# A change to a kernel

A Trainium2 kernel in Tile. Each change is traced through the code before it is run; then its result is given, and at the end why.

## The inputs

From the reference program:

~~~python
D_MODEL = 1024
BATCH = 1
SEQ = 128
DEPTH = 2
DEC_BATCH = 1
DEC_SEQ = 512
PAST_LEN = 128
GRID_W = 64
N_MIXERS = 2
N_ATTN_LAYERS = (DEPTH + 1) // 2
N_REC_LAYERS = DEPTH // 2
N_HEADS = 16
N_KV_HEADS = 4
HEAD_DIM = D_MODEL // N_HEADS
AXIS_DIM = HEAD_DIM // 2
ATTN_WIDTH = N_HEADS * HEAD_DIM
KV_WIDTH = N_KV_HEADS * HEAD_DIM
Q_BLOCK = 128
ROPE_THETA = 10000.0
REC_EXPAND = 128
N_REC_HEADS = D_MODEL // REC_EXPAND
REC_DK = REC_EXPAND
REC_DV = D_MODEL // N_REC_HEADS
REC_KEY_WIDTH = N_REC_HEADS * REC_DK
REC_VAL_WIDTH = N_REC_HEADS * REC_DV
CHUNK = 16
NORM_EPS = 1e-6
LN_EPS = 1e-5
DEEPNORM_ALPHA = (2.0 * DEPTH) ** 0.25
DEEPNORM_BETA = (8.0 * DEPTH) ** -0.25
kernel_name = "hybrid_gqa_hgrn2_diffusion_step"
_drawn_inputs = setup_inputs
def setup_inputs(seed: int = 0) -> dict:
    key = jax.random.key(seed)
    ks = jax.random.split(key, 20)
    f32 = jnp.float32
    attn_in_w = 2 * ATTN_WIDTH + 2 * KV_WIDTH
    rec_in_w = 3 * REC_KEY_WIDTH + 2 * REC_VAL_WIDTH
    return {
        'x_prompt': jax.random.normal(ks[0], (BATCH, SEQ, D_MODEL), f32),
        'x_sample': jax.random.normal(ks[1], (DEC_BATCH, DEC_SEQ, D_MODEL), f32),
        'cache_k': jax.random.normal(ks[2], (DEC_BATCH, N_ATTN_LAYERS, PAST_LEN, N_KV_HEADS, HEAD_DIM), f32),
        'cache_v': jax.random.normal(ks[3], (DEC_BATCH, N_ATTN_LAYERS, PAST_LEN, N_KV_HEADS, HEAD_DIM), f32),
        'state_rec': 0.5 * jax.random.normal(ks[4], (DEC_BATCH, N_REC_LAYERS, 2, N_REC_HEADS, REC_DK, REC_DV), f32),
        'c': jax.random.normal(ks[5], (DEC_BATCH, D_MODEL), f32),
        'c_ctx': jax.random.normal(ks[6], (D_MODEL,), f32),
        'ada_w': 0.3 * D_MODEL ** -0.5 * jax.random.normal(ks[7], (DEPTH, D_MODEL, 3 * D_MODEL), f32),
        'ada_b': 0.02 * jax.random.normal(ks[8], (DEPTH, 3 * D_MODEL), f32),
        'attn_w_in': D_MODEL ** -0.5 * jax.random.normal(ks[9], (N_ATTN_LAYERS, D_MODEL, attn_in_w), f32),
        'attn_q_gain': 1.0 + 0.05 * jax.random.normal(ks[10], (N_ATTN_LAYERS, HEAD_DIM), f32),
        'attn_k_gain': 1.0 + 0.05 * jax.random.normal(ks[11], (N_ATTN_LAYERS, HEAD_DIM), f32),
        'attn_w_out': DEEPNORM_BETA * ATTN_WIDTH ** -0.5 * jax.random.normal(ks[12], (N_ATTN_LAYERS, ATTN_WIDTH, D_MODEL), f32),
        'rec_w_in': D_MODEL ** -0.5 * jax.random.normal(ks[13], (N_REC_LAYERS, D_MODEL, rec_in_w), f32),
        'rec_lower_bounds': 0.1 * jax.random.normal(ks[14], (DEPTH, 2, REC_KEY_WIDTH), f32),
        'rec_norm_gain': 1.0 + 0.05 * jax.random.normal(ks[15], (N_REC_LAYERS, REC_DV), f32),
        'rec_w_out': DEEPNORM_BETA * REC_VAL_WIDTH ** -0.5 * jax.random.normal(ks[16], (N_REC_LAYERS, REC_VAL_WIDTH, D_MODEL), f32),
        'ln_gain': 1.0 + 0.05 * jax.random.normal(ks[17], (DEPTH, D_MODEL), f32),
        'ln_bias': 0.02 * jax.random.normal(ks[18], (DEPTH, D_MODEL), f32),
    }
def setup_inputs(seed=0):
    import zlib
    import numpy as np
    out = dict(_drawn_inputs(seed))
    spreads = {}
    factors = {'cache_k': 8.0,
     'cache_v': 8.0,
     'state_rec': 8.0,
     'attn_q_gain': 8.0,
     'attn_w_out': 5.79,
     'rec_norm_gain': 28.04}
    for name, (base, spread) in spreads.items():
        noise = np.random.default_rng([zlib.crc32(name.encode()), seed]).standard_normal(out[name].shape)
        drawn = base * np.exp(spread * noise) if base else spread * noise
        out[name] = jnp.asarray(drawn.astype(out[name].dtype))
    for name, factor in factors.items():
        out[name] = (out[name] * factor).astype(out[name].dtype)
    return out
~~~

## The kernel

This version passes the check below. Parts that the changes do not touch are left out, as marked.

~~~python
import math
from collections import deque
from contextlib import ExitStack
import numpy as np
import concourse.bass as bass
import concourse.tile as tile
from concourse import mybir
from concourse._compat import with_exitstack
F32 = mybir.dt.float32
F32R = mybir.dt.float32r
U8 = mybir.dt.uint8
AF = mybir.ActivationFunctionType
ALU = mybir.AluOpType
AX = mybir.AxisListType
P = 128
D = 1024
KT = D // P
TS = 4
TT = 5
NT = TT * P
CW = 256
NH = 16
NKV = 4
HD = 64
# ... lines 25 to 27 left out
NORM_EPS = 1e-6
LN_EPS = 1e-5
ALPHA = 4.0 ** 0.25
HALVES = ((0, 320), (320, 640))
RAW_AHEAD = 2
LEAD = (1, 1)
RAW_START = 8
EARLY = 2
D_SCALE = 2
D_OUTS = 2
SIDE_T = 2.2
SIDE_B = 0.62
D_GLA = 6.0
D_LEV = 2.3
D_KT = 2.0
D_ST = 3.0
# ... lines 44 to 48 left out
class Side:
    def __init__(self, *items):
        self.items = list(items)
    def step(self):
        while self.items:
# ... lines 54 to 56 left out
            try:
                next(self.items[0][1])
                return True
            except StopIteration:
                self.items.pop(0)
# ... lines 62 to 65 left out
    def finish(self):
        while self.step():
            pass
def weave(main, side, ratio):
    acc = 0.0
    for _ in main:
        acc += ratio
        while acc >= 1.0:
            acc -= 1.0
            side.step()
class Lane:
    def __init__(self):
        self.t, self.due, self.gens = 0.0, 0.0, deque()
    def add(self, gen):
        self.gens.append([gen, self.t])
    def step(self):
        gen, start = self.gens[0]
        gap = next(gen, None)
        if gap is None:
            self.gens.popleft()
            self.due = self.t
        elif start is None:
# ... lines 88 to 95 left out
    def finish(self, left=0):
        while len(self.gens) > left:
            self.step()
def drain(gen):
    for _ in gen:
        pass
@with_exitstack
def hybrid_step(ctx: ExitStack, tc: tile.TileContext, a: dict, o: dict):
    nc = tc.nc
    PSUM = bass.MemoryType.PSUM
    def pool(name, bufs, **kw):
        return tc.tile_pool(name=name, bufs=bufs, **kw)
    const = ctx.enter_context(pool("const", 1))
    tiny = ctx.enter_context(pool("tiny", 4))
# ... lines 110 to 131 stand in the diff
    nc.scalar.dma_start(small, a["small"])
    ident, sel = small[:, :P], small[:, P:P + 2]
    cond = small[:, 130:146].rearrange("p (k s) -> p k s", k=KT)
    adab = small[:, 146:]
    sil = const.tile([P, KT, 32], F32, name="sil")
# ... lines 137 to 139 left out
    nc.vector.tensor_copy(identr, ident)
# ... lines 141 to 145 left out
    def rsqrt(out, in_, scale, eps, op=ALU.mult):
        n = in_.shape[-1]
        t = tiny.tile([P, NKV * TT], F32, tag="rs", name="rs_t")
        nc.vector.tensor_scalar(t[:, :n], in_, scale, eps, op, ALU.add)
# ... lines 150 to 152 left out
    pin, pass_on = tc.keep_in_program_order, lambda ins: ins
    def pump():
        while order:
# ... lines 156 to 159 left out
            if src[0] == "x":
                c = slice(src[1] * CW, (src[1] + 1) * CW)
                pin(nc.sync.dma_start(xt[:, :TS, c], a["xs"][:, c].rearrange("(t p) d -> p t d", p=P)))
                pin(nc.sync.dma_start(xt[:, TS, c], a["xp"][:, c]))
# ... lines 164 to 168 left out
            (pass_on if src[0][:3] == "rec" else pin)(nc.sync.dma_start(raw, piece(src)))
            ahead.append((src, raw))
# ... lines 171 to 175 left out
    def split_piece(hi, lo, src, lo_eng=None, after=()):
# ... lines 177 to 179 left out
        with ExitStack() as st:
            for ins in after:
                st.enter_context(tc.issue_after(ins))
            nc.scalar.copy(hi, raw)
            (lo_eng or nc.gpsimd).tensor_tensor(lo, raw, hi.bitcast(F32), ALU.subtract)
# ... lines 185 to 192 left out
    class Weights:
        def __init__(self, name, c, engs=None, after=()):
            self.h, self.l = [], []
            for i in range(2):
                hi = wtile([P, 1024], F32R, tag="whi", name="whi")
                lo = wtile([P, 1024], F32R, tag="wlo", name="wlo")
                split_piece(hi, lo, (name, c, i), engs and engs[i], after)
                self.h.append(hi[:].rearrange("p (k n) -> p k n", k=4))
                self.l.append(lo[:].rearrange("p (k n) -> p k n", k=4))
        def hi(self, k):
            return self.h[k // 4][:, k % 4, :]
        def lo(self, k):
# ... lines 205 to 210 left out
    rowp = ctx.enter_context(pool("rowp", 2))
# ... lines 212 to 219 left out
        for part in range(2):
# ... lines 221 to 228 left out
        ps = bank1("adaps2")
# ... lines 230 to 233 left out
    def ada_row(ps):
        row = rowp.tile([P, CW], F32, tag="row", name="row")
# ... lines 236 to 242 left out
        ps = bank1("adaps2")
# ... lines 244 to 251 left out
    def ada_gen(sups):
        for sup in sups:
            acc = rowp.tile([P, CW], F32, tag="row", name="acc")
            nc.gpsimd.dma_start(acc, a["ada_bias"][sup])
            for i in range(4):
                ps = bank1("adaps")
                ada_mms(ps, sup, i)
                nc.vector.tensor_tensor(acc, acc, ps[:, :CW], ALU.add)
# ... lines 260 to 265 left out
    def feat_mms(ps, w, mt, j, hhi, hlo):
        c, t = slice(mt * P, (mt + 1) * P), slice(*HALVES[j])
        for k in range(KT):
            nc.tensor.matmul(ps[:, :320], w.hi(k)[:, c], hhi[:, k, t], start=(k == 0), stop=False)
            nc.tensor.matmul(ps[:, :320], w.hi(k)[:, c], hlo[:, k, t], start=False, stop=False)
            nc.tensor.matmul(ps[:, :320], w.lo(k)[:, c], hhi[:, k, t], start=False, stop=(k == KT - 1))
    def tok_gen(out, w, tt, hhi, hlo):
        t = slice(tt * P, (tt + 1) * P)
        for k in range(KT):
            nc.tensor.matmul(out, hhi[:, k, t], w.hi(k), start=(k == 0), stop=False)
            nc.tensor.matmul(out, hhi[:, k, t], w.lo(k), start=False, stop=False)
            nc.tensor.matmul(out, hlo[:, k, t], w.hi(k), start=False, stop=(k == KT - 1))
# ... lines 278 to 292 left out
    for c4 in range(4):
        lead = [("ada_m", part * KT + 2 * c4, 0) for part in range(2)]
        order.append(("x", c4))
        order.extend(lead)
        order.append(("attn_kv", 0, c4))
        order.extend(("ada_m", part * KT + 2 * c4 + 1, 0) for part in range(2))
        if c4 == 1:
            order.append(("rope",))
# ... lines 301 to 312 left out
    left = ctx.enter_context(ExitStack())
    right = ctx.enter_context(ExitStack())
    def lpool(name, bufs):
        return left.enter_context(pool(name, bufs))
    def rpool(name, bufs):
        return right.enter_context(pool(name, bufs, side="right"))
    hp = lpool("hp", 1)
    hhi = hp.tile([P, KT, NT], F32R, tag="hhi", name="hhi")
    hlo = hp.tile([P, KT, NT], F32R, tag="hlo", name="hlo")
# ... lines 322 to 327 left out
    qg = qtab.tile([P, HD], F32, name="qg")
    r0 = ExitStack()
    raw0 = r0.enter_context(pool("raw0", RAW_START, side="right"))
    pq = ExitStack()
    prep = pq.enter_context(pool("prep", 1))
# ... lines 333 to 339 stand in the diff
    def bank_any(name):
        if not pop:
            return bank1(name)[:]
        n = spin[0] % 6
        spin[0] += 1
        if n < 2:
            return bank2(name)[:, 0, :]
        return pop[0].tile([P, 512], F32, tag="po", name=name)[:] if n == 2 else bank1(name)[:]
    rtab = wa.enter_context(pool("rtab", 1))
    wpa = wa.enter_context(pool("wpa", 2))
# ... lines 350 to 353 left out
    with pool("xin", 1) as xin:
        scale1 = view(adab, KT, [[3 * KT, 2], [1, KT]])
        nc.gpsimd.tensor_scalar(scale1, scale1, 1.0, 1.0, ALU.add, ALU.mult)
        rope = xin.tile([P, 2, TS, HD], F32, name="rope")
        def rope_loads():
            pin(nc.sync.dma_start(rope, a["rope"]))
            for g, nm in ((qg, "q_gain"), (kg, "k_gain")):
                pin(nc.sync.dma_start(g, a[nm].to_broadcast((P, HD))))
        h32 = xin.tile([P, KT, NT], F32, name="h32")
        def flip(c4):
            for n, (tt0, m) in enumerate(UNITS):
                ps = bank1("xps")[:, :2 * m * P].rearrange("p (f n) -> p f n", f=2)
                for f in range(2):
                    ft = 2 * c4 + f
                    for i in range(m):
                        nc.tensor.transpose(ps[:, f, i * P:(i + 1) * P], xt[:, tt0 + i, ft * P:(ft + 1) * P], ident)
                dst = h32[:, 2 * c4:2 * c4 + 2, tt0 * P:(tt0 + m) * P]
                (nc.vector.tensor_copy, nc.scalar.copy)[n % 2](dst, ps)
        def modulate(ft):
            h = h32[:, ft, :]
            for s, c in enumerate((slice(0, 512), slice(512, NT))):
                nc.vector.tensor_scalar(h[:, c], h[:, c], shsc[0][:, 1, ft, s:s + 1], shsc[0][:, 0, ft, s:s + 1],
                                        ALU.mult, ALU.add)
            nc.scalar.copy(hhi[:, ft, :], h)
            nc.vector.tensor_tensor(hlo[:, ft, :], h, hhi[:, ft, :].bitcast(F32), ALU.subtract)
# ... lines 379 to 381 left out
        def kv_split(i):
            hi = wtile([P, 1024], F32R, tag="whi", name="kvhi")
            lo = wtile([P, 1024], F32R, tag="wlo", name="kvlo")
            split_piece(hi, lo, ("attn_kv", 0, i), LEAD_LO[i % 2])
            wkv.append((hi, lo))
        def kv_mms(ft):
            hi, lo = (w[:, ft % 2 * 512:(ft % 2 + 1) * 512] for w in wkv[ft // 2])
            for tt in range(TT):
                t = slice(tt * P, (tt + 1) * P)
                nc.tensor.matmul(acc[tt], hhi[:, ft, t], hi, start=(ft == 0), stop=False)
                nc.tensor.matmul(acc[tt], hhi[:, ft, t], lo, start=False, stop=False)
                nc.tensor.matmul(acc[tt], hlo[:, ft, t], hi, start=False, stop=(ft == KT - 1))
        for ft in range(KT):
# ... lines 395 to 398 left out
            row = ada_row(ps)
# ... lines 400 to 403 left out
            ada_feat_out(ft, row)
# ... lines 405 to 410 left out
    r0.close()
    gs = gsp.tile([P, KT, NT], F32, tag="gs", name="gs")
    kvp = rpool("kvp", 1)
    KC = 768
    kk = kvp.tile([P, NKV, KC], F32R, name="kk")
    klo = kvp.tile([P, NKV, KC], F32R, name="klo")
    for e in range(2):
        nc.gpsimd.memset(klo[HD * (1 - e):HD * (2 - e), e::2, :].bitcast(F32), 0.0)
    vv = kvp.tile([P, 6, CW], F32, name="vv")
# ... lines 420 to 432 left out
    def rms_apply(ps, n, rstd, off=0):
# ... lines 434 to 462 left out
    def rope_apply(qn, tt0, n, cos, sin, g, r=None):
# ... lines 464 to 475 left out
        nc.vector.tensor_tensor(view(r, 0, [[32, 8 * n], [16, 2], [1, 16]]),
                                view(r, 0, [[32, 8 * n], [16, 2], [1, 16]]),
                                view(u, 16, [[32, 8 * n], [-16, 2], [1, 16]]), ALU.add)
        return r
    def split_k(r, n, col):
        s2 = prep.tile([P, 1024], F32R, tag="s2", name="s2", bufs=2)
        sl = rtab.tile([P, 2 * CW], F32R, tag="sl", name="sl", bufs=2)
        nc.scalar.copy(view(s2, 0, [[P, 4 * n], [HD, 2], [1, HD]]), view(r, 0, [[HD, 4 * n], [0, 2], [1, HD]]))
        nc.vector.tensor_tensor(view(sl, 0, [[HD, 4 * n], [1, HD]]), view(r, 0, [[HD, 4 * n], [1, HD]]),
                                view(s2, 0, [[P, 4 * n], [1, HD]]).bitcast(F32), ALU.subtract)
        def back():
            for i in range(n):
# ... lines 488 to 495 left out
                c = slice(col + i * P, col + (i + 1) * P)
                nc.scalar.copy(kk[:, :, c], ps.rearrange("p (a b) -> p a b", a=NKV))
                for e in range(2):
                    r = slice(HD * e, HD * (e + 1))
                    nc.vector.tensor_copy(klo[r, e::2, c], ps2[r, :2 * P].rearrange("p (a b) -> p a b", a=2))
        return back
    last_split = []
    def q_split(r, tt0, n, odd, X, alloc):
# ... lines 504 to 506 left out
        last_split[:] = [nc.scalar.copy(hv, rv).ins,
                         nc.vector.tensor_tensor(view(s2, HD * (1 - odd), [[P, 4 * n], [1, HD]]), rv, hv.bitcast(F32),
                                                 ALU.subtract).ins]
        def back(i):
            pt = alloc("qps")
            pr = pt[:].bitcast(F32R)
# ... lines 513 to 516 left out
            nc.scalar.copy(X[:, :, c0:c0 + P], pt[:].rearrange("p (a b) -> p a b", a=4))
        return back
    def tok_unit(w, tt0, n, name):
        ps = bank1(name)
        for i in range(n):
            yield from tok_gen(ps[:, i * CW:(i + 1) * CW], w, tt0 + i, hhi, hlo)
        return ps
    def q_gen(c, X, fill):
        w = Weights("attn_w_in", c, (nc.vector, nc.vector), tuple(last_split))
        yield
        next(fill)
        yield
        pend = None
        for tt0, n in UNITS:
            ps = yield from tok_unit(w, tt0, n, "qmm")
# ... lines 532 to 538 left out
            next(fill, None)
# ... lines 540 to 543 left out
            pend = (q_split(qn, tt0, n, c % 2, X, bank1), n)
        yield
        for _ in fill:
            yield
        for i in range(pend[1]):
            pend[0](i)
            yield
    xq = [rpool("xq0", 1)]
# ... lines 552 to 559 stand in the diff
        ws = {0: first_w}
        def settle():
            while backs:
                backs.popleft()()
        rk = rtab.tile([P, NKV * TT], F32, name="rk")
        def k_stats():
            ss = rtab.tile([P, NKV * TT], F32, name="ssk")
            for tt0, m in UNITS:
# ... lines 568 to 570 left out
                nc.vector.tensor_reduce(ss[:, NKV * tt0:NKV * (tt0 + m)], t[:].rearrange("p (h d) -> p h d", d=HD), AX.X, ALU.add)
# ... lines 572 to 584 left out
        def k_split(n):
            tt0, m = UNITS[n]
            backs.append(split_k(kr[tt0], m, P * (tt0 + 1)))
        def v_job(tt):
            (nc.scalar.copy, nc.vector.tensor_copy)[tt % 2](vv[:, tt + 1, :], acc[tt][:, CW:])
            if tt == TS:
                nc.gpsimd.dma_start(o["new_v"], vv[:, tt + 1, :])
# ... lines 592 to 597 left out
        def q_job(n):
# ... lines 599 to 601 left out
            backs.append(lambda: [back(i) for i in range(m)])
        ck = prep.tile([P, CW], F32, tag="ck", name="ck")
        tc.keep_in_program_order(nc.scalar.dma_start(ck, a["cache_k"]))
        tc.keep_in_program_order(nc.scalar.dma_start(vv[:, 0, :], a["cache_v"]))
        ws[6] = Weights("attn_w_in", 6, LEAD_LO)
        w = ws.pop(0)
        q0, kr = [], {}
        for n, (tt0, m) in enumerate(UNITS):
            ps = bank_any("pmm")
            for i in range(m):
                drain(tok_gen(ps[:, i * CW:(i + 1) * CW], w, tt0 + i, hhi, hlo))
            q0.append(ps)
# ... lines 614 to 623 left out
        later = [lambda n=n: q_job(n) for n in range(3)] + [lambda: backs.append(split_k(ck, 1, 0))]
        later += [lambda n=n: k_split(n) for n in range(3)]
        step = 0
        for ch in range(6, 10):
            if ch < 9:
                ws[ch + 1] = Weights("attn_w_in", ch + 1, LEAD_LO)
            w = ws.pop(ch)
            for mt in range(2):
                for j, (t0, t1) in enumerate(HALVES):
                    ps = bank_any("gps")
                    feat_mms(ps, w, mt, j, hhi, hlo)
                    nc.scalar.activation(gs[:, 2 * (ch - 6) + mt, t0:t1], ps[:, :320], AF.Silu)
                    step += 1
                    if step % 2 or not later:
                        settle()
                    if step % 2 and later:
                        later.pop(0)()
                    if step > 16 - EARLY:
                        next(att)
    def score_mms(out, X, c, h, t0, k0, k1):
        nc.tensor.matmul(out, X[:, h, t0:t0 + P], kk[:, c, k0:k1], start=True, stop=False)
        nc.tensor.matmul(out, X[:, h, t0:t0 + P], klo[:, c, k0:k1], start=False, stop=True)
    def keep_pt(ps, w, eng):
        t = sm.tile([P, w], F32, tag=f"pt{w}", name="pts", bufs={512: 6, 256: 4}[w])
        eng(t, ps[:, :w])
        return t
    later = []
    def defer(n, fn):
        if n == 0:
            fn()
        else:
            later.append([n, fn])
    def tick():
        due = [f for f in later if f[0] <= 1]
        later[:] = [f for f in later if f[0] > 1]
        for f in later:
            f[0] -= 1
        for _, fn in due:
            fn()
    def av_mms(pot, slot, c, moving, first, last):
        for j in (1, 0):
            nc.tensor.matmul(pot[j * HD:(j + 1) * HD, :CW], vv[:, slot, c * HD:(c + 1) * HD], moving[j], start=first, stop=last)
    def av_out(pot, gt):
        tv = pot[:, :CW]
        tv = tv.rearrange("p (a b) -> p a b", a=2) if len(gt.shape) == 3 else tv
        defer(D_OUTS, lambda: tc.keep_in_program_order(nc.vector.tensor_tensor(gt, tv, gt, ALU.mult)))
    sm0 = rpool("sm0", 3)
    probs = [(sm0, 3)]
    nprob = [-1]
    def prob_tile(name):
        ring = [p for p, n in probs for _ in range(n)]
# ... lines 675 to 677 left out
    def prompt_unit(c):
        st = {}
        def front():
            X = Xs[c]
            psc = bank2("pscp")
            for h in range(4):
                score_mms(psc[:, 0, h * P:(h + 1) * P], X, c, h, TS * P, 640, 768)
            nm = tiny.tile([P, 4], F32, tag="nm", name="nmp")
            nc.vector.tensor_reduce(nm, psc[:, 0, :].rearrange("p (a b) -> p a b", a=4), AX.X, ALU.max, negate=True)
            p = st["p"] = prob_tile("pp")
# ... lines 688 to 697 left out
        def trans():
            pt = bank1("ptp")
            for h in range(4):
                s = (h % 2 * 2 + h // 2) * P
                nc.tensor.transpose(pt[:, s:s + P], st["p"][:, h * P:(h + 1) * P], ident)
            st["s"] = keep_pt(pt, 512, nc.scalar.copy)
        def apply():
            pot = pop[0].tile([P, 512], F32, tag="po", name="potp")
            av_mms(pot, 5, c, [st["s"][:, j * CW:(j + 1) * CW] for j in range(2)], True, True)
            av_out(pot, gs[:, 2 * c:2 * c + 2, 512:])
        return c, [front], [trans, lambda: None], apply
    live = {}
    front_of = [0]
    back_of = [0]
    def sample_unit(c, h, qh):
        j = h % 2
        ps, pts = {}, {}
        def front(i):
            sc = bank2("sc")
            for n, (k0, k1) in enumerate(HALVES):
                score_mms(sc[:, n, :320], Xs[c], c, h, (2 * qh + i) * P, k0, k1)
# ... lines 719 to 724 left out
                rs = tiny.tile([P, 4], F32, tag="rc", name="rc")
                nc.vector.reciprocal(rs[:, 0:1], su[:, 0:1])
                nc.gpsimd.tensor_scalar(p, p, rs[:, 0:1], 1.0, ALU.mult, ALU.mult)
            defer(D_SCALE, scale)
        def trans(k0, m):
            pt = bank1("pt")
            for i in range(m):
                for q in range(2):
                    nc.tensor.transpose(pt[:, i * 256 + q * P:i * 256 + (q + 1) * P],
                                        ps[q][:, (k0 + i) * P:(k0 + i + 1) * P], ident)
            pts[k0] = keep_pt(pt, m * 256, nc.scalar.copy if m == 2 else nc.vector.tensor_copy)
            for i in range(m):
                live[j, k0 + i] = pts[k0][:, i * 256:(i + 1) * 256]
        def pair():
            mine = {k: live.pop(k) for k in list(live)}
            def apply():
                pot = pop[0].tile([P, 512], F32, tag="po", name="pot")
                for n, k in enumerate((4, 0, 1, 2, 3)):
                    av_mms(pot, k, c, [mine[0, k], mine[1, k]], n == 0, n == 4)
                av_out(pot, gs[:, 2 * c + h // 2, qh * 256:(qh + 1) * 256])
# ... lines 745 to 747 left out
    def att_gen(side):
        units = []
        for c in range(4):
            units += [sample_unit(c, j, qh) for qh in range(2) for j in range(2)] + [prompt_unit(c)]
            units += [sample_unit(c, 2 + j, qh) for qh in range(2) for j in range(2)]
        AHEAD = 2
        def fronts(u):
            if u >= len(units):
                return []
            c, fr = units[u][:2]
            front_of[0] = c
            side.until(f"q{c}")
# ... lines 760 to 766 left out
                yield
        pending = []
        def flush():
            while pending:
                run(pending.pop(0))
                yield
        for u, (c, _, back, end) in enumerate(units):
            fr = fronts(u + AHEAD)
            for n, b in enumerate(back):
                run(b)
                yield
                if n == 1:
                    yield from flush()
                if n and fr:
                    run(fr.pop(0))
                    yield
            for f in fr:
                run(f)
                yield
            back_of[0] = c
            if end:
                pending.append(end if len(back) == 2 else end())
        yield from flush()
        while later:
            tick()
    side = Side()
    att = att_gen(side)
    lead_in(att)
    wa.close()
    rings[:] = [wpb]
    sm = rpool("sm", 4)
    probs.append((sm, 4))
    xq.append(rpool("xq1", 1))
# ... lines 800 to 810 left out
    nc.vector.tensor_tensor(mx, lbr[:, 0], lbr[:, 1], ALU.add)
# ... lines 812 to 814 left out
    nc.vector.tensor_tensor(lbt, lbr[:, 0], lbr[:, 1], ALU.add)
    nc.vector.tensor_tensor(lbt, lbt, lbr[:, 0], ALU.subtract)
    nc.vector.tensor_scalar(omlb, lbt, -1.0, 1.0, ALU.mult, ALU.add)
    def h1_mod():
        modA = const.tile([P, KT, 2], F32, name="modA")
        modB = const.tile([P, KT, 2], F32, name="modB")
        nc.vector.tensor_tensor(modA, shsc[1][:, 1], view(lnc, 0, [[1, KT], [0, 2]]), ALU.mult)
        nc.vector.tensor_tensor(modB, shsc[1][:, 1], view(lnc, KT, [[1, KT], [0, 2]]), ALU.mult)
        nc.vector.tensor_tensor(modB, modB, shsc[1][:, 0], ALU.add)
        return modA, modB
    wo = {}
    def wo_gen(layer, pieces, wpool):
        for nh, i in pieces:
            hi = wpool.tile([P, 1024], F32R, tag=f"wohi{nh}{i}", name="wohi")
            lo = wpool.tile([P, 1024], F32R, tag=f"wolo{nh}{i}", name="wolo")
            wo[nh, i] = tuple(t[:].rearrange("p (k n) -> p k n", k=2) for t in (hi, lo))
            split_piece(hi, lo, ("attn_w_out" if layer == 0 else "rec_w_out", nh, i), nc.vector)
            yield
    def split_act(dst_hi, dst_lo, src, eng=None):
        nc.scalar.copy(dst_hi, src)
        (eng or nc.vector).tensor_tensor(dst_lo, src, dst_hi.bitcast(F32), ALU.subtract)
    def split_gs(ks):
        for k in ks:
            split_act(hhi[:, k, :], hlo[:, k, :], gs[:, k, :], nc.gpsimd if k < 6 else nc.vector)
            yield
    ws = ExitStack()
    woa = []
    def prefetch_gen():
        wb.close()
        pq.close()
        woa.append(ws.enter_context(pool("woa", 1)))
        yield from wo_gen(0, PIECES[:4], woa[0])
    def q_next(c):
        Xs[c] = xq[c % 2].tile([P, 4, NT], F32R, tag="X", name=f"X{c}")
        yield from q_gen(c, Xs[c], ada_gen((c - 1,)))
    for c in range(1, 4):
        side.items.append((f"q{c}", q_next(c), lambda c=c: front_of[0] >= c - 1))
    side.items.append(("a", ada_gen((3,)), lambda: back_of[0] == 3))
    side.items += [("w", prefetch_gen()), ("s", split_gs(range(6)), lambda: back_of[0] == 3)]
    weave(att, side, SIDE_B)
    side.finish()
# ... lines 856 to 862 stand in the diff
    rings[:] = [wr]
    cs = ExitStack()
    lnp = cs.enter_context(pool("lnp", 1, side="right"))
    wob = cs.enter_context(pool("wob", 1, side="right"))
    def bank_of(ps, nh, c):
        return ps[nh, c.start][:, 0, c] if isinstance(ps, dict) else ps[:, nh, c]
    def out_mms(ps, tt, nh, ghi, glo, ks=range(KT), c=slice(0, 512)):
        t = slice(tt * P, (tt + 1) * P)
        out = bank_of(ps, nh, c)
        for k in ks:
            hi, lo = (w[:, k % 2, c] for w in wo[nh, k // 2])
            nc.tensor.matmul(out, ghi[:, k, t], hi, start=(k == 0), stop=False)
            nc.tensor.matmul(out, ghi[:, k, t], lo, start=False, stop=False)
            nc.tensor.matmul(out, glo[:, k, t], hi, start=False, stop=(k == KT - 1))
    class Norm:
        def __init__(self, tt):
            self.tt, self.ps = tt, bank2("outp")
            self.x = lnp.tile([P, D], F32, tag="x", name="x", bufs=2)
            nc.gpsimd.dma_start(self.x, xd[tt])
            self.y = lnp.tile([P, D], F32, tag="y", name="y", bufs=2)
            self.st = tiny.tile([P, 2, 6], F32, tag="st", name="st")
        def half(self, nh):
            s = slice(nh * 512, (nh + 1) * 512)
            y = self.y[:, s]
            g = gate[0][:, 1 if self.tt == TS else 0, s]
            nc.vector.tensor_tensor(y, self.ps[:, nh, :], g, ALU.mult)
            nc.vector.scalar_tensor_tensor(y, self.x[:, s], ALPHA, y, ALU.mult, ALU.add)
            nc.vector.bn_stats(self.st[:, nh, :], y)
        def finish(self):
            y = self.y
            mv = tiny.tile([P, 2], F32, tag="mv", name="mv")
            nc.vector.bn_aggr(mv, self.st[:].rearrange("p a b -> p (a b)"))
            rt = tiny.tile([P, 8], F32, tag="rstd", name="rstdl")
            rstd = rt[:, 0:1]
            rsqrt(rstd, mv[:, 1:2], 1.0, LN_EPS)
            for nh in range(2):
                s = slice(nh * 512, (nh + 1) * 512)
                nc.vector.tensor_scalar(y[:, s], y[:, s], mv[:, 0:1], rstd, ALU.subtract, ALU.mult)
            nc.sync.dma_start(x1d[self.tt], y)
    class Out:
        def __init__(self, tt, ps, last=False):
            self.tt, self.ps, self.last, self.n = tt, ps, last, 0
            self.x = resid.pop(tt)
            self.y = lnp.tile([P, D], F32, tag="y", name="y", bufs=3)
            self.st = tiny.tile([P, 4, 6], F32, tag="st", name="st")
        def half(self, *parts):
            todo = []
            for nh, c in parts:
                s = slice(nh * 512 + c.start, nh * 512 + c.stop)
# ... lines 912 to 914 left out
                todo.append((nh, s, y))
            for nh, s, y in todo:
                nc.vector.scalar_tensor_tensor(y, self.x[:, s], ALPHA, y, ALU.mult, ALU.add)
                if self.last:
                    for i in range(s.start, s.stop, CW):
                        nc.vector.bn_stats(self.st[:, self.n, :], self.y[:, i:i + CW])
                        self.n += 1
                else:
                    j = junk.tile([P, 512], F32, tag="j", name="j")
                    nc.scalar.activation(j, y, AF.Copy, accum_out=self.st[:, nh, 0:1])
        def spread(self):
            t = self.st
            nc.vector.tensor_scalar(t[:, 0, 1:2], t[:, 0, 0:1], t[:, 1, 0:1], -1.0 / D, ALU.add, ALU.mult)
            nc.vector.tensor_scalar(t[:, 0, 2:3], t[:, 0, 1:2], D ** -0.5, 0.0, ALU.mult, ALU.add)
# ... lines 929 to 932 left out
        def rstd(self):
            rt = tiny.tile([P, 8], F32, tag="rstd", name="rstdl")
            self.rs = rt[:, 0:1]
            if self.last:
                mv = tiny.tile([P, 2], F32, tag="mv", name="mv")
                nc.vector.bn_aggr(mv, self.st[:, :self.n, :].rearrange("p a b -> p (a b)"))
                self.mean, self.op = mv[:, 0:1], ALU.subtract
                rsqrt(self.rs, mv[:, 1:2], 1.0, LN_EPS)
            else:
                self.mean, self.op = self.st[:, 0, 1:2], ALU.add
                rsqrt(self.rs, self.st[:, 1, 1:2], self.st[:, 1, 2:3], LN_EPS, ALU.add)
        def finish(self):
            x, y = self.x, self.y
            hs = [slice(nh * 512, (nh + 1) * 512) for nh in range(2)]
            for s in hs:
                nc.vector.scalar_tensor_tensor(x[:, s], y[:, s], self.mean, lng[:, s], self.op, ALU.mult)
            for nh, s in enumerate(hs):
                nc.vector.scalar_tensor_tensor(x[:, s], x[:, s], self.rs, lnb[:, s], ALU.mult, ALU.add)
                (nc.scalar if self.last and nh else nc.sync).dma_start(yd[self.tt][:, s], x[:, s])
    drain(split_gs(range(6, 8)))
    drain(wo_gen(0, PIECES[4:], wob))
    first_half.__exit__(None, None, None)
    h1hi = gsp.tile([P, KT, NT], F32R, tag="gs", name="h1hi")
    def h1_tile(tt, y):
        s = 1 if tt == TS else 0
        pt = bank2("h1t")
        for ft in range(KT):
            nc.tensor.transpose(pt[:, ft // 4, (ft % 4) * P:(ft % 4 + 1) * P], y[:, ft * P:(ft + 1) * P], ident)
        t = slice(tt * P, (tt + 1) * P)
        for nh in range(2):
            h = lnp.tile([P, 512], F32, tag="h", name="h1", bufs=2)
            for f in range(4):
                ft = 4 * nh + f
                src, dst = pt[:, nh, f * P:(f + 1) * P], h[:, f * P:(f + 1) * P]
# ... lines 967 to 969 left out
                else:
                    nc.vector.tensor_scalar(dst, src, ma, mb, ALU.mult, ALU.add)
            f = slice(4 * nh, 4 * nh + 4)
# ... lines 973 to 976 left out
    def proj_gen(h, H, first):
        loc, wvg = {}, []
        def tiles():
            H["A"] = g2.tile([P, 4 * NT], F32, tag="A", name="A")
# ... lines 981 to 984 left out
        def load(i, spare=None):
            if spare is None:
                hi = wr.tile([P, 1024], F32R, tag="whi", name="rhi")[:]
                lo = wr.tile([P, 1024], F32R, tag="wlo", name="rlo")[:]
            else:
                w = spare.tile([P, 2, 1024], F32R, tag="gate" if spare is gsp else "A", name="wspare")
                hi, lo = w[:, 0, :], w[:, 1, :]
            split_piece(hi, lo, ("rec_w_in", h, i), nc.vector)
            return hi, lo
        def load_q(i, spare=None):
            w = load(i + 2, spare)
            loc[i] = [bank2("rps")] + [t.rearrange("p (k n) -> p k n", k=KT) for t in w]
        def load_vg(spare):
            for i in range(2):
                wvg.append([t.rearrange("p (k n) -> p k n", k=4) for t in load(i, spare if i else None)])
        def vg_mms(tt):
            if tt % 4 == 0:
                loc["vg", tt // 4] = bank2("vgps")
            out = wide(loc["vg", tt // 4])[:, tt % 4 * CW:(tt % 4 + 1) * CW]
            t = slice(tt * P, (tt + 1) * P)
            for k in range(KT):
                hi, lo = (w[:, k % 4, :] for w in wvg[k // 4])
                nc.tensor.matmul(out, h1hi[:, k, t], hi, start=(k == 0), stop=False)
                nc.tensor.matmul(out, h1hi[:, k, t], lo, start=False, stop=False)
                nc.tensor.matmul(out, h1lo[:, k, t], hi, start=False, stop=(k == KT - 1))
                if k % 4 == 3:
                    yield 1.28
        def mms(i, j):
            ps, hi, lo = loc[i]
            t = slice(*HALVES[j])
            for k in range(KT):
                nc.tensor.matmul(ps[:, j, :320], hi[:, k, :], h1hi[:, k, t], start=(k == 0), stop=False)
                nc.tensor.matmul(ps[:, j, :320], hi[:, k, :], h1lo[:, k, t], start=False, stop=False)
                nc.tensor.matmul(ps[:, j, :320], lo[:, k, :], h1hi[:, k, t], start=False, stop=(k == KT - 1))
                if k % 4 == 3:
                    yield 1.6
        def evac_vg():
            s = g1.tile([P, NT], F32, tag="s", name="s")
            for i, n in ((0, 4), (1, 1)):
                pv = wide(loc["vg", i])[:, :n * CW].rearrange("p (t e d) -> p e t d", t=n, e=2)
                c = slice(i * 4 * P, (i * 4 + n) * P)
                def tok(t):
                    return t[:, c].rearrange("p (t d) -> p t d", t=n)
                nc.scalar.copy(tok(H["v"]), pv[:, 0])
                nc.scalar.activation(tok(s), pv[:, 1], AF.Sigmoid)
                nc.vector.tensor_tensor(tok(H["g"]), pv[:, 1], tok(s), ALU.mult)
        def evac(i):
# ... lines 1032 to 1042 left out
            nc.vector.tensor_scalar(T[:, fo:fo + NT], s, om, lb, ALU.mult, ALU.add)
# ... lines 1044 to 1047 left out
            if d == 1:
                kd = loc["kd"] = g1.tile([P, NT], F32, tag="s2", name="kd")
                nc.vector.tensor_tensor(kd, A[:, KF:KF + NT], A[:, KB:KB + NT], ALU.add)
        load_vg(None if first else gsp)
        if first:
# ... lines 1053 to 1055 left out
        for tt in range(TS):
            yield from vg_mms(tt)
        if first:
            load_q(0, g2)
        yield from vg_mms(TS)
        lane.finish(1)
        tiles()
        evac_vg()
        for i in range(3):
# ... lines 1065 to 1068 left out
            yield from mms(i, 0)
            yield from mms(i, 1)
            evac(i)
        H["q"], H["kd"] = loc["q"], loc["kd"]
        yield 0.0
    lane = Lane()
    H = {}
    first = proj_gen(0, H, True)
    next(first)
    norms = {}
    for tt, nh in ((0, 0), (1, 0), (0, 1), (1, 1), (2, 0), (2, 1), (3, 0), (3, 1), (4, 0), (4, 1)):
        if nh == 0:
            norms[tt] = Norm(tt)
        out_mms(norms[tt].ps, tt, nh, hhi, hlo)
        norms[tt].half(nh)
        if nh == 1:
            norms[tt].finish()
            if tt > 1:
                h1_tile(tt - 1, norms[tt - 1].y)
            elif tt == 1:
                h1_tile(0, norms[0].y)
    for _ in range(4):
        next(first)
    h1_tile(TS, norms[TS].y)
    for _ in range(4):
        next(first)
    cs.close()
    ws.close()
    ghi = hp.tile([P, KT, NT], F32R, tag="hhi", name="ghi")
    glo = hp.tile([P, KT, NT], F32R, tag="hlo", name="glo")
    cs = ExitStack()
    g2 = cs.enter_context(pool("g2", 2, side="right"))
    gx = ExitStack()
    g1 = gx.enter_context(pool("g1", 1, side="right"))
# ... lines 1103 to 1108 left out
    def gla_gen(h, H):
        A, T, v, g = H["A"], H["T"], H["v"], H["g"]
# ... lines 1111 to 1115 left out
        def kcopy(w):
            nb = NT // (2 * w)
            kc = g1.tile([P, NT], F32, tag="kc", name="kc")
            nc.scalar.copy(view(kc, 0, [[2 * w, nb], [w, 2], [1, w]]), view(A, KF, [[2 * w, nb], [KB - KF + w, 2], [1, w]]))
# ... lines 1120 to 1126 left out
        def merge(i, pt):
            nc.vector.copy_predicated(blocks(near[:], 32), view(masks, i * 32, [[0, TT], [1, 32]]), blocks(pt[:, :32 * TT], 32))
        w = 1
        for lev in range(7):
            nb = NT // (2 * w)
            pt = wide(bank2("lv"))
            for c in range(TT):
                if lev < 5:
                    for b in range(4):
                        t0 = c * P + 32 * b
                        nc.tensor.matmul(pt[32 * b:32 * b + 32, 32 * c:32 * c + 32], kc[:, t0:t0 + 32],
                                         view(A, QB + t0, [[2 * w, 16 // w], [QF - QB + w, 2], [1, w]]), start=True, stop=True)
                else:
                    for b in range(P // w):
                        ko, qo = (KB, QB) if b % 2 else (KF, QF)
                        s0, t0 = c * P + w * b, c * P + w * (b ^ 1)
                        nc.tensor.matmul(pt[w * b:w * b + w, w * c:w * c + w], A[:, ko + s0:ko + s0 + w], A[:, qo + t0:qo + t0 + w],
# ... lines 1144 to 1151 left out
            if lev == 0:
                nc.scalar.copy(near, pt[:, :32 * TT])
            elif lev < 5:
                merge(lev, pt)
            if lev == 4:
                pt = wide(bank2("dg"))
                for c in range(TT):
                    for b in range(4):
                        t = slice(c * P + b * 32, c * P + (b + 1) * 32)
                        nc.tensor.matmul(pt[32 * b:32 * b + 32, 32 * c:32 * c + 32], H["kd"][:, t], H["q"][:, t], start=True, stop=True)
                merge(0, pt)
                for b in range(4):
                    r = slice(32 * b, 32 * b + 32)
                    nc.gpsimd.tensor_copy(blocks(At[r, :], P)[:, :, r], blocks(near[r, :], 32))
                residual.step()
            elif lev > 4:
                for b in range(P // w):
                    r, o_ = slice(w * b, w * b + w), slice(w * (b ^ 1), w * (b ^ 1) + w)
# ... lines 1170 to 1203 left out
        on = g1.tile([P, NT], F32, tag="on", name="on")
# ... lines 1205 to 1215 left out
        pt = bank2("oT")
# ... lines 1217 to 1223 left out
    class Residual:
        def __init__(self):
            self.todo = deque((n, tt) for n in range(4) for tt in range(TT))
            self.live = []
            self.gb = None
        def load(self, n, tt):
            pin = tc.keep_in_program_order
# ... lines 1231 to 1238 left out
        def step(self):
            pin = tc.keep_in_program_order
# ... lines 1241 to 1250 left out
    slots = []
    def wo_piece(n):
        nh, i = OUT1[n]
        hi, lo = slots[2 * n], slots[2 * n + 1]
        wo[nh, i] = tuple(t.rearrange("p (k n) -> p k n", k=2) for t in (hi, lo))
# ... lines 1256 to 1260 left out
        slots.extend(wr.tile([P, 1024], F32R, tag=t, name=t)[:] for t in ("whi", "wlo"))
# ... lines 1262 to 1274 left out
    def out_k(tt, k):
        if tt not in outs:
            outs[tt] = bank2("outp")
        for nh in range(2):
            out_mms(outs[tt], tt, nh, ghi, glo, [k])
    def tail_steps():
        slots.extend(wr.tile([P, 1024], F32R, tag=t, name=t)[:] for t in ("whi", "wlo"))
        wo_piece(3)
        for tt in range(2):
# ... lines 1284 to 1298 left out
        for ks in ((0,), (1,), (2,), (3, 4, 5), (6,)):
            for k in ks:
                out_k(2, k)
            yield
    gate[1] = g2.tile([P, 2, D], F32, tag="A", name="gate1")
# ... lines 1304 to 1307 left out
    for tt in range(2):
        out_k(tt, 0)
    lane.finish(1)
    steps = tail_steps()
    for _ in lane.gens[0][0]:
        next(steps, None)
    drain(steps)
    gx.close()
    ls = ExitStack()
    lnp = ls.enter_context(pool("lnp1", 1, side="right"))
    xq1 = ls.enter_context(pool("xq1", 3, side="right"))
    junk = ls.enter_context(pool("junk", 2, side="right"))
    for tt in (3, 2, 4):
        load_resid(tt, xq1.tile([P, D], F32, tag="x1", name="x1"))
    ln1 = g2.tile([P, 2, D], F32, tag="A", name="ln1")
# ... lines 1323 to 1325 left out
    whole = slice(0, 512)
# ... lines 1327 to 1331 left out
    outs[3] = bank2("outp")
    o3 = Out(3, outs[3])
    out_mms(o3.ps, 3, 0, ghi, glo)
# ... lines 1335 to 1338 left out
    o0.finish()
    o3.half(both[0])
    out_mms(o3.ps, 3, 1, ghi, glo)
    o1.finish()
# ... lines 1343 to 1346 left out
    o4 = Out(4, {(0, 0): bank2("outp"), (1, 0): bank2("outp")}, True)
    out_mms(o4.ps, 4, 0, ghi, glo)
    for out in (o3, o2):
        out.spread()
    for out in (o3, o2):
        out.rstd()
        out.finish()
    o4.half(both[0])
    for c in (slice(0, CW), slice(CW, 512)):
        if c.start:
            o4.ps[1, CW] = bank2("outp")
        out_mms(o4.ps, 4, 1, ghi, glo, c=c)
        o4.half((1, c))
    o4.rstd()
    o4.finish()
    ls.close()
# ... lines 1363 to 1369 stand in the diff
    rows = np.repeat(np.arange(n // GRID_W, dtype=np.float32), GRID_W)
    cols = np.tile(np.arange(GRID_W, dtype=np.float32), n // GRID_W)
    ax = HD // 2
    inv = (1.0 / (np.float32(ROPE_THETA) ** (np.arange(0, ax, 2, dtype=np.float32) / np.float32(ax)))).astype(np.float32)
    ar, ac = rows[:, None] * inv[None, :], cols[:, None] * inv[None, :]
# ... lines 1375 to 1414 left out
def kernel(**inputs):
    import concourse.bacc as _bacc
    from concourse.bass_utils import run_bass_kernel_spmd as _run
# ... lines 1418 to 1431 left out
~~~

## The check

Each version is built for the chip and then run in the instruction-level simulator with its race detector on. The run must end, and the outputs must be finite and agree with the reference within bounds. A version can fail by a data race, a semaphore race, a deadlock, NaN or inf, wrong values, a read of memory that it has not written, or a refusal by the build. The simulator fills memory that was never written with NaN and refuses most reads of bytes that still belong to an earlier tile. Tile gives a tile its slot at its first write; tiles of one tag take their slots in the order in which the code first writes them, while other ready work may be reordered; a deadlock over slots is found when the kernel is built. The race detector takes semaphore waits and drains, with what follows from them, as order. Queue order serves between TensorE's matmuls and transposes, except in the row-tile case below; on another engine it does not order a compute instruction's write after an earlier compute instruction's read, whatever the distance. It also counts as data races, when nothing orders them, two engines on one PSUM bank and 32-partition quadrant, reads included; two matmuls from different row tiles of one tiling mode into one bank and quadrant; and two Pool instructions in which different Q7 cores both read or both write the same 16 partitions, the cores being counted from each operand's start partition. A wait on an engine's compute instruction covers its earlier compute instructions. Most reads of SBUF or PSUM bytes last written under another tensor's name are refused, padding included.

## Change 1, to the kernel above

~~~diff
--- before.py
+++ after.py
@@ -110,22 +110,14 @@
     rawp = ctx.enter_context(pool("rawp", 3))
     dram = ctx.enter_context(pool("dram", 1, space=bass.MemoryType.DRAM))
     pools = {}
+    pairs, turn2 = [], [0]
     def bank2(name):
-        return pools["b2"].tile([P, 2, 512], F32, tag="b2", name=name)
+        turn2[0] += 1
+        return pairs[turn2[0] % len(pairs)].tile([P, 2, 512], F32, tag="b2", name=name)
     def bank1(name):
         if "b1" not in pools:
             return bank2(name)[:, 0, :]
         return pools["b1"].tile([P, 512], F32, tag="b1", name=name)
-    class Phase:
-        def __init__(self, n2, n1):
-            self.st = ExitStack()
-            if n2:
-                pools["b2"] = self.st.enter_context(pool("b2", n2, space=PSUM))
-            pools.pop("b1", None)
-            if n1:
-                pools["b1"] = self.st.enter_context(pool("b1", n1, space=PSUM))
-        def close(self):
-            self.st.close()
     first_half = tc.block(schedule_with_timeline_sim=True)
     first_half.__enter__()
     small = const.tile([P, 194], F32, name="small")
@@ -333,7 +325,8 @@
     wb = ExitStack()
     wpb = wb.enter_context(pool("wpb", 2))
     wa = ExitStack()
-    ph = Phase(0, 3)
+    ph = ExitStack()
+    pools["b1"] = ph.enter_context(pool("b1", 3, space=PSUM))
     pst = ExitStack()
     pacc = pst.enter_context(pool("pacc", 1, space=PSUM))
     spin = [0]
@@ -552,8 +545,8 @@
     Xs = {0: xq[0].tile([P, 4, NT], F32R, tag="X", name="X0")}
     def open_rest():
         pst.close()
-        pools["b2"] = ph.st.enter_context(pool("b2", 2, space=PSUM))
-        pop.append(ph.st.enter_context(pool("pop", 1, space=PSUM)))
+        pairs.append(ctx.enter_context(pool("b2", 2, space=PSUM, side="right")))
+        pop.append(ph.enter_context(pool("pop", 1, space=PSUM)))
     pop = []
     def lead_in(att):
         backs = deque()
@@ -856,7 +849,10 @@
     modA, modB = h1_mod()
     ph.close()
     right.close()
-    ph = Phase(4, 0)
+    del pools["b1"]
+    pairs[:] = [pairs[0], ctx.enter_context(pool("b2l", 2, space=PSUM))]
+    pairs[:] = [pairs[1], pairs[1], pairs[0], pairs[0]]
+    turn2[0] = -1
     h1p = rpool("h1p", 1)
     h1lo = h1p.tile([P, KT, NT], F32R, tag="h1lo", name="h1lo")
     wr = rpool("wr", 2)
@@ -1363,7 +1359,6 @@
     cs.close()
     right.close()
     left.close()
-    ph.close()
 _OUTS = {"yp": (128, 1024), "ys": (512, 1024), "new_k": (128, 256), "new_v": (128, 256), "new_s": (2, RH, P, P)}
 def _constants():
     n = TS * P
~~~

### Trace

1. The hunks in order.
 - `bank2` now increments `turn2[0]` and draws from `pairs[turn2[0] % len(pairs)]`, tag `b2`, 2 banks a tile. `class Phase` goes.
 - `ph` becomes an `ExitStack` holding `b1`, 3 banks.
 - `open_rest` opens `b2` (2 slots, 4 banks) on `ctx` with `side="right"`, and `pop` (1 bank) on `ph`.
 - After `ph.close()`, `b1` is deleted, `b2l` (2 slots, 4 banks) opens, `pairs` becomes [b2l, b2l, b2, b2], and `turn2` is -1.
 - The last `ph.close()` goes.

2. Do the banks fit? At the start `b1` takes 3 and `pacc` takes five accumulators `acc[tt]`, 3 + 5 = 8. After `pst.close()` there are `b1` 3, `pop` 1 and `b2` 2 × 2 = 4, again 8. After `ph.close()` the left side is empty and `b2` keeps 4. `b2l` adds 4, so 8. The PSUM total closes at the 8 banks that the Trainium skill's PSUM page gives per partition.

3. Does pool closing stay nested? `pop` and `b1` are on `ph` and close in reverse. `b2` is the only printed pool on the right side of PSUM, and it outlives them. `b2l` and `b2` close with `ctx`, in reverse order of opening. SBUF pools on `left` and `right` close earlier by their own stacks. Nothing printed is left open beneath a closed pool.

4. Are names and indices valid in the first half? Before `open_rest`, `bank_any` returns `bank1`, and `b1` is in `pools`. Afterwards `len(pairs)` is 1, so every index is 0 and `b2` has the same two slots as before. The bank placement moves: `b2` lies on the far end and `pop` beside `b1`, both over banks of `pacc`. Reuse follows the releases of `acc`, whose last reads do not depend on `q0`. That part closes.

5. The second half by numbers. The first `bank2` gives turn 0, b2l; turn 1, b2l; turns 2 and 3, b2; turn 4, b2l. Formerly one tag had four slots and a new tile took any free one. Now tile n can take only a slot of its own pair. The cycle of four equals the old behaviour only if lifetimes end in ring order. The question is whether any tile outlives the next four allocations.

6. The norm loop, taking no call from the left-out lines of `proj_gen`'s first step: Norm 0 and 1 at turns 0 and 1; `h1_tile(0)` 2; Norm 2 at 3; `h1_tile(1)` 4; Norm 3 at 5; `h1_tile(2)` 6; Norm 4 at 7; `h1_tile(3)` 8. `vg` 0 is turn 9 and `h1_tile(TS)` 10. Turn 4 needs turn 0 or 1, both of which have been fully written and have reads that wait for nothing later. `load_q(0, g2)` is 11 and `vg` 1 is 12, which can take turn 8's slot. Any turn 13 after `evac_vg` finds both released. An offset of one changes which pair each uses, but these lifetimes are short, so no cycle shows here.

7. Middle heads: `vg` 0 stays live while `lane` runs the previous head's `gla_gen`. That generator allocates an `lv` tile for each of 7 levels, a `dg` at level 4 and an `oT`, at least 9 turns. One held slot leaves its pair with one. If `vg` 0 and `vg` 1 land in one pair, a later `lv` would wait for `evac_vg`, which stands after `lane.finish(1)`. Other ready work may be reordered, and the lines of `tiles` are left out, so this stays possible only.

8. The tail. `for tt in range(2): out_k(tt, 0)` allocates `outs[0]` and `outs[1]` at turns n and n+1 and writes them by matmul with k = 0. `out_mms` gives `stop` only at `k == KT - 1`, k = 7, and needs `ghi[:, 7]`, which the last head's `gla_gen` makes. Then `lane.finish(1)` leaves one generator, and `for _ in lane.gens[0][0]` runs it. So both tiles are live across the levels of that head, at least 9 further `bank2` calls.

9. Case n even. Turns n and n+1 are one pair, for example n = 4: indices 0 and 1, both b2l. Turns n+2 and n+3 use the other pair. Turn n+4 is an `lv` or similar tile of the running `gla_gen` in the full pair. It needs `outs[0]` or `outs[1]` released, which needs their k = 7 matmuls, which need the output of that same generator. First writes within a pool tag keep code order, so this tile cannot go ahead of `outs`. The cycle is closed with no other slot to use. Formerly the two slots left over simply rotated.

10. Case n odd, for example n = 5: turn 5 is b2l and turn 6 is b2, so each pair keeps one free slot. `tail_steps` is advanced at each yield of the generator and reaches `out_k(2, k)`, which allocates `outs[2]` and also holds it until k = 7. One pair is then full. Of any four consecutive turns two fall in that pair, so at most two more allocations escape before the next one hits it. If the generator still allocates then, `oT` included, the same cycle closes. The lines that fix the number of yields and the parity of n are left out. The `None` default in `next(steps, None)` allows for steps that run out while the generator still runs, which suits an early `outs[2]`.

11. Could another failure come first? The tile shape `[P, 2, 512]` is unchanged and each tile still owns whole banks, so no new bank sharing arises. No operand changes memory or engine. After the tail, `o4` takes three tiles when the older outputs are already on their way out. Nothing there is earlier than a cycle over slots, which the build finds.

12. Weighing. The bank total and the nesting close. The long-lived `outs` tiles defeat a fixed turn over two pairs: certainly for even n, and very probably for odd n through `outs[2]`. The forecast is that the build finds a deadlock over the `b2` slots in the last head.

Verdict before the run: it deadlocks (chance of passing: 13 in 100).

### Result

The version deadlocked.

~~~text
DeadlockException: Deadlock detected!
Tile ln1_9853 (needed by I-9854, InstDMACopy from kernel.py::1321) is waiting for a slot of tag 'A' of pool 'g2' (bufs=2); all of that tag's slots are held by A_9005, gate1_9393.
Tile kp_9735 (needed by I-9736, InstMatmult from kernel.py::1173) is waiting for a slot of tag 'b2' of pool 'b2l' (bufs=2); all of that tag's slots are held by outp_9403, outp_9728.
If the tiles on a line above must be live at the same time, raise bufs= for their tag or give some of them another tag.
  line 1421, in kernel: with tile.TileContext(nc) as tc:
~~~

## Trying a fix

Step 10 found this fault. On the message's second line `kp_9735` wants tag `b2` of `b2l`, whose slots `outp_9403` and `outp_9728` hold: one of the first two `outs`, and likely `outs[2]`, both live until k = 7. The fixed turn in `bank2` set it off. `ln1_9853`, waiting on `A_9005`, likely follows from it. A repair must keep `outs[0]` and `outs[1]` in one pair and the generator in the other.

~~~diff
--- before.py
+++ after.py
@@ -1302,6 +1302,9 @@
     load_resid(0, xp.tile([P, D], F32, name="x1"))
     load_resid(1, g2.tile([P, 2 * NT], F32, tag="T", name="x1")[:, :D])
+    duo = pairs[::2]
+    pairs[:] = duo[:1]
     for tt in range(2):
         out_k(tt, 0)
+    pairs[:] = duo[1:]
     lane.finish(1)
     steps = tail_steps()
@@ -1341,4 +1344,5 @@
     o2 = Out(2, outs[2])
     o2.half(*both)
+    pairs[:] = duo
     o4 = Out(4, {(0, 0): bank2("outp"), (1, 0): bank2("outp")}, True)
     out_mms(o4.ps, 4, 0, ghi, glo)
~~~

`outs[0]` and `outs[1]` fill `b2l`; later generator tiles rotate in `b2`, and `outs[2]` leaves them one slot there, the same count as before the change. `outs[3]` then takes a slot of `b2` once the generator ends, and `o4` alternates over both pools. No bank is added. The risks are a left-out `bank2` call or an operand held across yields, and values or races that the deadlock hid. The earlier heads were scheduled without a reported wait, so passing is likely. Chance of passing: 80 in 100.

The patched version passed the check.

The patched version passed, so the build found an order for the tail; it was not run on a chip. The patch cures the fault for the check. "A repair must keep" is too strong: one pool of four slots would also serve. From the first `out_k` calls to the `o4` line, `b2l` takes no later tile even when free. The earlier heads keep the fixed turn of step 7. Neither `pairs[:] = duo[1:]` nor `pairs[:] = duo` was tested alone.

## Why change 1 failed

The deciding rule comes from the message: a tile waits for a slot of its own tag in its own pool. A free slot in the other pool does not help it. Before the change `Phase(4, 0)` gave tag `b2` one pool of four slots. Three outputs held open until k = 7 then still left a fourth slot, which any later tile could take.

On a chip. The build stops while the instructions are being ordered, so no program exists and nothing reaches a chip.

The trace in hindsight. The forecast of a deadlock was right. Step 10 decided it: early outputs split over the pairs, then likely `outs[2]` fills one. The ids fit that case, with 9728 − 9403 = 325, whereas `outs[0]` and `outs[1]` are opened back to back. The even case of step 9 is thus likely not what the message reports; it was not run. The blocked tile is `kp`, a kind that the trace did not list, so its count of at least 9 was only a lower bound. Steps 7 and 10 rested on left-out lines, and step 10 said so about the yields and parity. The hazard that step 7 left possible, two `vg` tiles filling one pair, did not become a deadlock: the patched version keeps the turn for those heads and passed.

To carry over. When one pool of interchangeable slots is split into pools chosen by a fixed turn, list the tiles held open across the later allocations and place each by its turn. If they can fill one pool while the tile that leads to their release is sent there, a free slot in the other pool does not help.
